# A change to a kernel

A Trainium2 kernel in Tile. Each change is traced through the code before it is run; then its result is given, and at the end why.

## The inputs

From the reference program:

~~~python
D_MODEL = 1024
BATCH = 1
SEQ = 1024
DEPTH = 1
HEAD_DIM = 64
ATTN_HEADS = 8
ATTN_W = ATTN_HEADS * HEAD_DIM
CONV_W = 256
MEM_HEADS = 4
MEM_W = MEM_HEADS * HEAD_DIM
MIX_W = ATTN_W + CONV_W + MEM_W
N_MEM = 256
DILATED_PATTERNS = ((128, 1), (512, 4), (2048, 16))
ROPE_THETA = 500000.0
ROT_DIM = HEAD_DIM // 4
CONV_K = 31
FFN_CONV_K = 3
D_FF = 2816
IN_COLS = 3 * ATTN_W + 2 * CONV_W + MEM_W
SPLITS = (ATTN_W, 2 * ATTN_W, 3 * ATTN_W, 3 * ATTN_W + 2 * CONV_W)
NORM_EPS = 1e-6
NEG_INF = -1e30
kernel_name = "hybrid_dilated_conformer_memory_block"
_drawn_inputs = setup_inputs
def setup_inputs(seed: int = 0) -> dict:
    key = jax.random.key(seed)
    ks = jax.random.split(key, 24)
    f32 = jnp.float32
    def nrm(k, shape, scale):
        return jax.random.normal(k, shape, f32) * scale
    def gain(k, shape):
        return 1.0 + 0.02 * jax.random.normal(k, shape, f32)
    offsets = jax.random.randint(ks[2], (BATCH, 1), 0, 1024, dtype=jnp.int32)
    positions = (jnp.arange(SEQ, dtype=jnp.int32)[None, :] + offsets).astype(jnp.int32)
    return {
        "x": nrm(ks[0], (BATCH, SEQ, D_MODEL), 1.0),
        "mem": nrm(ks[1], (BATCH, N_MEM, D_MODEL), 1.0),
        "positions": positions,
        "mix_norm_g": gain(ks[3], (DEPTH, D_MODEL)),
        "mem_norm_g": gain(ks[4], (DEPTH, D_MODEL)),
        "w_in": nrm(ks[5], (DEPTH, D_MODEL, IN_COLS), D_MODEL ** -0.5),
        "w_mem_kv": nrm(ks[6], (DEPTH, D_MODEL, 2 * MEM_W), D_MODEL ** -0.5),
        "q_norm_g": gain(ks[7], (DEPTH, HEAD_DIM)),
        "k_norm_g": gain(ks[8], (DEPTH, HEAD_DIM)),
        "mq_norm_g": gain(ks[9], (DEPTH, HEAD_DIM)),
        "mk_norm_g": gain(ks[10], (DEPTH, HEAD_DIM)),
        "conv_dw_w": nrm(ks[11], (DEPTH, CONV_K, CONV_W), CONV_K ** -0.5),
        "conv_dw_b": nrm(ks[12], (DEPTH, CONV_W), 0.02),
        "conv_ln_g": gain(ks[13], (DEPTH, CONV_W)),
        "conv_ln_b": nrm(ks[14], (DEPTH, CONV_W), 0.02),
        "w_out": nrm(ks[15], (DEPTH, MIX_W, D_MODEL), MIX_W ** -0.5),
        "ffn_norm_g": gain(ks[16], (DEPTH, D_MODEL)),
        "w_up": nrm(ks[17], (DEPTH, D_MODEL, 2 * D_FF), D_MODEL ** -0.5),
        "ffn_dw_w": nrm(ks[18], (DEPTH, FFN_CONV_K, 2 * D_FF), FFN_CONV_K ** -0.5),
        "ffn_dw_b": nrm(ks[19], (DEPTH, 2 * D_FF), 0.02),
        "w_down": nrm(ks[20], (DEPTH, D_FF, D_MODEL), D_FF ** -0.5),
    }
def setup_inputs(seed=0):
    import zlib
    import numpy as np
    out = dict(_drawn_inputs(seed))
    spreads = {}
    factors = {'mix_norm_g': 7.666,
     'mem_norm_g': 8.0,
     'q_norm_g': 8.0,
     'k_norm_g': 8.0,
     'mq_norm_g': 8.0,
     'mk_norm_g': 8.0,
     'conv_dw_b': 33.774,
     'conv_ln_g': 39.736,
     'conv_ln_b': 43.016,
     'ffn_norm_g': 14.155,
     'ffn_dw_b': 14.051}
    for name, (base, spread) in spreads.items():
        noise = np.random.default_rng([zlib.crc32(name.encode()), seed]).standard_normal(out[name].shape)
        drawn = base * np.exp(spread * noise) if base else spread * noise
        out[name] = __import__('jax').numpy.asarray(drawn.astype(out[name].dtype))
    for name, factor in factors.items():
        out[name] = (out[name] * factor).astype(out[name].dtype)
    return out
~~~

## The kernel

This version passes the check below. Parts that the changes do not touch are left out, as marked.

~~~python
from fractions import Fraction
import numpy as np
import concourse.bass as bass
import concourse.tile as tile
from concourse import mybir
F = mybir.dt.float32
R = mybir.dt.float32r
I32 = mybir.dt.int32
AF = mybir.ActivationFunctionType
OP = mybir.AluOpType
AX = mybir.AxisListType.X
PSUM = bass.MemoryType.PSUM
DRAM = bass.MemoryType.DRAM
S, D = 1024, 1024
NT = S // 128
KT = D // 128
FF = 2816
NF = FF // 128
EPS = 1e-6
MAGIC = 12582912.0
BIG, RAW, SC, TAPS = 16, 4, 2, (0, 3)
ROUNDS = [[4, 5, 0], [1, 6, 7], [2, 3]]
def constants():
# ... lines 24 to 37 left out
    parts = []
# ... lines 39 to 44 left out
    row = np.tile(np.r_[inv, np.array(parts, np.float32)], (128, 1))
    c["small"] = np.concatenate([np.eye(128, dtype=np.float32), row], axis=1)
    return c
class Steps:
    def __init__(self):
        self.kinds, self.left, self.freed, self.work = {}, {}, [], []
    def kind(self, name, pool, count, tag=None, bufs=None):
        self.kinds[name] = pool, tag or name, bufs or count
        self.left[name] = count
    def new(self, name, shape, dtype=F):
        while not self.left[name]:
            yield
        self.left[name] -= 1
        pool, tag, bufs = self.kinds[name]
        return pool.tile(shape, dtype, name=name, tag=tag, bufs=bufs)
    def several(self, n, name, shape, dtype=F):
        tiles = []
        for _ in range(n):
            tiles.append((yield from self.new(name, shape, dtype)))
        return tiles
    def free(self, *names):
        self.freed += names
    def start(self, *work):
        self.work += work
    def tick(self):
        for name in self.freed:
            self.left[name] += 1
        self.freed = []
        done = [w for w in self.work[:] if next(w, self) is self]
        self.work = [w for w in self.work if w not in done]
def block(tc, a, out):
    nc = tc.nc
    pe, act, dve, pool, sp = nc.tensor, nc.scalar, nc.vector, nc.gpsimd, nc.sync
    def f32(ap):
        return ap.bitcast(F)
    def passes(n):
        return [(k, i, j) for k in n for i, j in ((0, 0), (0, 1), (1, 0))]
    def natural(t):
        return t.rearrange("p (q s r) -> p q r s", r=4, s=16)
    def classed(t):
        return t.rearrange("p (q r s) -> p q r s", r=4, s=16)
    cpool = tc.alloc_tile_pool(name="consts", bufs=1)
    dpool = tc.alloc_tile_pool(name="scratch", bufs=1, space=DRAM)
    small = cpool.tile([128, 141], F, name="small")
    ident, inv, tau = small[:, 0:128], small[:, 128:136], small[:, 136:141]
    sp.dma_start(small, a["c_small"])
    identr = cpool.tile([128, 128], R, name="identr")
    dve.tensor_copy(identr, ident)
    expo = cpool.tile([128, 4], F, name="expo")
    pool.memset(expo, -0.5)
    def rsqrt(dst, src, scale):
        pool.tensor_scalar(dst, src, scale, EPS, OP.mult, OP.add)
        pool.tensor_tensor(dst, dst, expo[:, : dst.shape[1]], OP.pow)
    qk_d = [dpool.tile([128, 4, S], F, name=f"qk_d{p}") for p in range(4)]
    v_d = [dpool.tile([S, 4, 128], F, name=f"v_d{c}") for c in range(2)]
    vr_d = [dpool.tile([4, 256, 4, 128], F, name=f"vr_d{c}") for c in range(2)]
    qm_d = dpool.tile([128, 4, S], F, name="qm_d")
    km_d = dpool.tile([128, 4, 256], F, name="km_d")
    vm_d = dpool.tile([256, 4, 128], F, name="vm_d")
    m_d = dpool.tile([128, 8, 2, S], F, name="m_d")
    stored = {}
    def count(key):
        stored[key] = stored.get(key, 0) + 1
    st = Steps()
    psp = tc.alloc_tile_pool(name="psum", bufs=1, space=PSUM)
    for name, n in (("proj", 2), ("turn", 2), ("s", 2), ("o", 1), ("z", 1)):
        st.kind(name, psp, n)
    at = tc.alloc_tile_pool(name="attention", bufs=1, side="right")
    for name, n in (("early", BIG), ("qk", 4), ("prob", 5), ("v", 2), ("pt", 2), ("u", 1), ("mx_part", 2)):
        st.kind(name, at, n, "big", BIG)
    for name, n in (("pairs", 1), ("qe", 1), ("stat", 2), ("z1", 1), ("z2", 1), ("w", 1), ("wd", 1), ("w2", 1),
                    ("rows", 1), ("wc", 1)):
        st.kind(name, at, n)
    masks = at.tile([128, 4, 256], F, name="masks")
    zero = at.tile([128, 1], F, name="zero")
    pool.memset(zero, 0.0)
    mixed, kind_of = {}, {4: "mx_a", 5: "mx_a", 0: "mx_a", 1: "mx_b", 2: "mx_b", 3: "mx_a", 6: "mx_a", 7: "mx_a"}
    def new_mixed(k):
        store = not st.left.get(kind_of[k])
        parts = yield from st.several(2, "mx_part" if store else kind_of[k], [128, S], R)
        return parts, store
    def finish_mixed(k, parts, store):
        if store:
            for i, t in enumerate(parts):
                sp.dma_start(m_d[:, k, i], f32(t))
            st.free("mx_part", "mx_part")
        else:
            mixed[k] = parts
        count(("mixed", k))
    def scores(t, ps, mask, nm, den):
        dve.tensor_tensor_reduce(t, ps, mask, -0.125, 3.0e38, OP.add, OP.min, nm)
        act.activation(t, t, AF.Exp, bias=nm, scale=-1.0, accum_out=den)
    def scores_of(n, blocks):
        probs, waiting = [], []
        for u in range(0, n + 2, 2):
            for x in waiting:
                scores(*x)
            if waiting:
                st.free("s")
                waiting = []
            if u < n:
                if u % 4 == 0:
                    prob = yield from st.new("prob", [128, 4, 256])
                ps = yield from st.new("s", [128, 2, 256])
                for i in range(2):
                    q, ks, mask, nm, den = blocks(u + i)
                    for j in range(2):
                        pe.matmul(ps[:, i], q, ks[j], start=(j == 0), stop=(j == 1))
                    waiting.append((prob[:, u % 4 + i], ps[:, i], mask, nm, den))
                    probs.append(prob[:, u % 4 + i])
                yield
        return probs
    def turned(blocks):
        hl = None
        for g in range(0, 12, 4):
            if g:
                if hl is None:
                    hl = yield from st.several(2, "pt", [128, 8, 128], R)
                hi, lo = (t[:, g - 4 : g] for t in hl)
                act.activation(hi, ps, AF.Copy)
                dve.tensor_tensor(lo, ps, f32(hi), OP.subtract)
                st.free("turn")
            if g < 8:
                ps = yield from st.new("turn", [128, 4, 128])
# ... lines 169 to 172 left out
    def gather(ps, terms):
        n = len(terms)
        for i, (c0, c1, val, pr) in enumerate(terms):
            pe.matmul(ps[:, c0:c1], val, pr, start=(i == 0), stop=(i == n - 1))
    def split_mixed(k, parts, src, cut=slice(None)):
        hi, lo = (t[:, cut] for t in parts)
        act.activation(natural(hi), classed(src), AF.Copy)
        yield
        dve.tensor_tensor(natural(lo), classed(src), f32(natural(hi)), OP.subtract)
    def softmax_weights(stat, probs, order, ready):
        z1 = yield from st.new("z1", [16, 2, 8, 8])
# ... lines 184 to 190 left out
        for g in range(2):
            for b in range(8):
                pe.matmul(ps[0:16, 128 * g + 16 * b : 128 * g + 16 * b + 16], ident[:, 16 * b : 16 * b + 16],
                          stat[:, g], start=True, stop=True)
        yield
        l1 = ps[0:16, 0:128].rearrange("p (b t j) -> p t j b", t=2, j=8)
# ... lines 197 to 235 left out
        yield
        for n, u in enumerate(order):
            pool.tensor_scalar(probs[u], probs[u], wc[:, u : u + 1], 0.0, OP.mult, OP.add)
            if n % SC == SC - 1:
# ... lines 240 to 242 left out
    def head(h):
        p, o = h // 2, h % 2
        while stored.get(("qk", p), 0) < NT:
            yield
        q, k, ks, qc = yield from st.several(4, "qk", [128, S], R)
        sp.dma_start(f32(q), qk_d[p][:, o])
        sp.dma_start(f32(k), qk_d[p][:, 2 + o])
# ... lines 250 to 261 left out
        def blocks(n):
# ... lines 263 to 270 left out
            else:
                if u == 0:
                    st.free("qk", "qe")
                c, r = u // 4, u % 4
                q_ap = qc[:, r, 128 * c : 128 * c + 128]
# ... lines 276 to 278 left out
        probs = yield from scores_of(16, blocks)
        st.free("qk", "qk", "qk")
        if h < 7:
            st.start(head(h + 1))
        ready = [0]
        order = [*range(8), 8, 9, 12, 13, 10, 11, 14, 15]
        st.start(softmax_weights(stat, probs, order, ready))
        while stored.get(("v", h // 4), 0) < NT:
            yield
        vn, vc = yield from st.several(2, "v", [128, NT, 128], R)
        sp.dma_start(f32(vn), v_d[h // 4][:, h % 4].rearrange("(b p) d -> p b d", p=128))
        sp.dma_start(f32(vc), vr_d[h // 4][:, :, h % 4].rearrange("r (c p) d -> p (r c) d", p=128))
# ... lines 291 to 307 left out
        for j in range(4):
# ... lines 309 to 319 left out
            if j != 2:
                st.free(*["prob"] * (1 if j < 2 else 2))
            terms = []
            if j < 2:
# ... lines 324 to 333 left out
            gather(ps, terms)
            st.free("pt", "pt")
            if j == 1 or j == 3:
                st.free("v")
# ... lines 338 to 343 left out
        to, frm = (64, 0) if h % 2 else (0, 64)
# ... lines 345 to 355 left out
    def memory_heads(p):
# ... lines 357 to 369 left out
        parts, store = yield from new_mixed(6 + p)
        for half in range(2):
            pairs = yield from st.new("pairs_m", [128, 512])
            for o in range(2):
                stat = yield from st.new("stat_m", [128, 3, 4])
                def blocks(u):
                    c0 = 512 * half + 128 * u
                    return (qs[o][:, c0 : c0 + 128], [kms[o][:, i] for i in range(2)], zero.to_broadcast([128, 256]),
                            stat[:, 0, u : u + 1], stat[:, 1, u : u + 1])
                prob = yield from scores_of(4, blocks)
                yield
                dve.reciprocal(stat[:, 2], stat[:, 1])
                yield
                for u in range(4):
                    pool.tensor_scalar(prob[u], prob[u], stat[:, 2, u : u + 1], 0.0, OP.mult, OP.add)
                yield
                st.free("stat_m")
                hl = yield from turned([prob[u][:, 128 * k : 128 * k + 128] for k in range(2) for u in range(4)])
                st.free("prob")
                ps = yield from st.new("o", [128, 512])
                gather(ps, [(0, 512, vms[o][:, k], part[:, 4 * k : 4 * k + 4]) for k in range(2) for part in hl])
                st.free("pt", "pt")
                yield
                to, frm = (64, 0) if o else (0, 64)
                dst = pairs[to : to + 64]
                act.activation(dst, ps[frm : frm + 64], AF.Copy)
                yield
                dve.tensor_tensor(dst, ps[to : to + 64], dst, OP.add)
                st.free("o")
            yield
            yield from split_mixed(6 + p, parts, pairs, slice(512 * half, 512 * half + 512))
            st.free("pairs_m")
        st.free("q_m", "km", "vm", "q_m", "km", "vm")
        yield
        finish_mixed(6 + p, parts, store)
        if p == 0:
            st.start(memory_heads(1))
    pw = tc.alloc_tile_pool(name="projections", bufs=1)
    for name, n in (("w_raw", 2), ("w_hi", 8), ("w_lo", 8)):
        st.kind(name, pw, n)
    with tc.tile_pool(name="p1", bufs=1, side="right") as p1:
        for name, n in (("raw", RAW), ("sq", 1), ("s4", 2), ("r4", 2),
                        ("t1", 1), ("t2", 1), ("hl", 2), ("out", 3), ("conv", 3), ("st6", 2), ("mv", 2), ("rv", 2)):
            st.kind(name, p1, n)
        hnT = [[pw.tile([128, 4, KT, 128], R, name=f"hnT{h}{i}") for i in range(2)] for h in range(2)]
        def by_row(src, name):
            t = yield from st.new("early", [128, D])
            sp.dma_start(t, bass.AP(tensor=src.tensor, offset=0, ap=[[0, 128], [1, D]]))
            return t
        class Chunk:
            def __init__(self, src, c0, n=1, step=256):
                self.src, self.c0, self.n, self.step, self.parts = src, c0, n, step, {}
        def load_chunks(chunks):
            for c in chunks:
                w = 256 // c.n
                for k2 in range(KT // 2):
                    raw = yield from st.new("w_raw", [128, 2, 256])
                    for k in range(2):
                        rows = c.src[256 * k2 + 128 * k : 256 * k2 + 128 * k + 128]
                        sp.dma_start(raw[:, k].rearrange("p (n w) -> p n w", n=c.n),
                                     bass.AP(tensor=rows.tensor, offset=rows.offset + c.c0,
                                             ap=[[rows.shape[1], 128], [c.step, c.n], [1, w]]))
                    st.start(split_chunk(c, k2, raw))
                    yield
        def split_chunk(c, k2, raw):
            yield
            yield
            hi = yield from st.new("w_hi", [128, 2, 256], R)
            lo = yield from st.new("w_lo", [128, 2, 256], R)
            act.activation(hi, raw, AF.Copy)
            yield
            pool.tensor_tensor(lo, raw, f32(hi), OP.subtract)
            st.free("w_raw")
            for k in range(2):
                c.parts[2 * k2 + k] = hi[:, k], lo[:, k]
        ss = p1.tile([128, 16], F, name="ss")
        rs = p1.tile([128, 16], F, name="rs")
        def norm_rows(src, g, col, parts, by_class):
            xn = yield from st.new("early", [128, D])
            act.activation(xn, src, AF.Square, accum_out=ss[:, col : col + 1])
            yield
            rsqrt(rs[:, col : col + 1], ss[:, col : col + 1], 1.0 / D)
            yield
            dve.scalar_tensor_tensor(xn, src, rs[:, col : col + 1], g, OP.mult, OP.mult)
            st.free("early")
            yield
            for half in range(2):
                ps = yield from st.new("s", [128, 4, 128])
                for k in range(4):
                    c0 = 128 * (4 * half + k)
                    pe.transpose(ps[:, k], xn[:, c0 : c0 + 128], ident)
                if half:
                    st.free("early")
                st.start(evacuate_rows(ps, col, *(t[:, 4 * half : 4 * half + 4] for t in parts), by_class))
                yield
        def evacuate_rows(ps, col, hi, lo, by_class):
            if by_class:
                ps = ps.rearrange("p k (e s r) -> p (k e) r s", r=4, s=16)
                hi, lo = (t.rearrange("p k (e r s) -> p (k e) r s", r=4, s=16) for t in (hi, lo))
            act.activation(hi, ps, AF.Copy)
            dve.tensor_tensor(lo, ps, f32(hi), OP.subtract)
            st.free("s")
            count(("norm", col))
            yield
        memT = [[], []]
        xs = []
        def load_x():
            for b in range(NT):
                t = yield from st.new("early", [128, D])
                sp.dma_start(t, a["x"][0, 128 * b : 128 * b + 128, :])
                xs.append(t)
                yield
        def norms():
            g = yield from by_row(a["mix_norm_g"], "g_mix")
            for b in range(NT):
                while len(xs) <= b:
                    yield
                yield from norm_rows(xs[b], g, b, [t[:, b % 4] for t in hnT[b // 4]], True)
            st.free("early")
            ms = []
            for t in range(2):
                m = yield from st.new("early", [128, D])
                sp.dma_start(m, a["mem"][0, 128 * t : 128 * t + 128, :])
                ms.append(m)
                for i in range(2):
                    memT[t].append((yield from st.new("early", [128, KT, 128], R)))
            g = yield from by_row(a["mem_norm_g"], "g_mem")
            yield
            yield
            for t in range(2):
                yield from norm_rows(ms[t], g, 8 + t, memT[t], False)
            st.free("early")
        rot_c = p1.tile([128, 8, 16], F, name="rot_c")
        rot_s = p1.tile([128, 8, 16], F, name="rot_s")
        def rotary():
            room = yield from st.new("early", [128, 1024])
            posr, posf = room[0:8, 0:128].bitcast(I32), room[0:8, 128:256]
            posT, ang, ang_h, ang_l = room[:, 256:264], room[:, 264:328], room[:, 328:392], room[:, 392:456]
            tot, sc = (room[:, c : c + 128].rearrange("p (i n) -> p i n", i=2) for c in (456, 584))
            touch = room[:, 712:713]
            sp.dma_start(posr, a["positions"].rearrange("o (b p) -> (o b) p", p=128))
            act.activation(touch, expo[:, 0:1], AF.Sin)
            dve.tensor_copy(posf.rearrange("p (e r s) -> p e r s", e=2, r=4),
                            posr.rearrange("p (e s r) -> p e r s", e=2, r=4))
            ps = yield from st.new("z", [128, 512])
            pe.transpose(ps[:, :8], posf, ident[:8, :8])
            dve.tensor_copy(posT, ps[:, :8])
            st.free("z")
            dve.tensor_tensor(ang.rearrange("p (b f) -> p b f", f=8),
                              posT[:, :, None].to_broadcast([128, 8, 8]),
                              inv[:, None, :].to_broadcast([128, 8, 8]), OP.mult)
            dve.tensor_scalar(ang_l, ang, 4097.0, 0.0, OP.mult, OP.add)
            dve.tensor_tensor(ang_h, ang_l, ang, OP.subtract)
            dve.tensor_tensor(ang_h, ang_l, ang_h, OP.subtract)
            dve.tensor_tensor(ang_l, ang, ang_h, OP.subtract)
            turn = yield from st.new("early", [128, 10, 64])
            whole = yield from st.new("early", [128, 10, 64])
            for i, part in enumerate((ang_h, ang_l)):
                dve.tensor_tensor(turn[:, 5 * i : 5 * i + 5],
                                  part[:, None, :].to_broadcast([128, 5, 64]),
                                  tau[:, :, None].to_broadcast([128, 5, 64]), OP.mult)
            yield
            def fraction(t, w):
                for _ in range(2):
                    dve.tensor_scalar(w, t, MAGIC, MAGIC, OP.add, OP.subtract)
                    dve.tensor_tensor(t, t, w, OP.subtract)
                    yield
            yield from fraction(turn, whole)
            dve.tensor_tensor(turn[:, 0:5], turn[:, 0:5], turn[:, 5:10], OP.add)
            dve.tensor_tensor(turn[:, 1:3], turn[:, 1:3], turn[:, 3:5], OP.add)
            dve.tensor_tensor(turn[:, 1], turn[:, 1], turn[:, 2], OP.add)
            dve.tensor_tensor(tot[:, 0], turn[:, 0], turn[:, 1], OP.add)
            dve.tensor_scalar(tot[:, 1], tot[:, 0], 1.0, 0.25, OP.mult, OP.add)
            yield from fraction(tot, whole[:, 0:2])
            dve.tensor_scalar(tot, tot, -0.5, 0.5, OP.max, OP.min)
            yield
            act.activation(sc, tot, AF.Sin, scale=6.2831845)
            yield
            sin, cos = (sc[:, i].rearrange("p (b f) -> p b f", f=8) for i in range(2))
            pool.tensor_scalar(rot_c[:, :, 0:8], cos, 1.0, 0.0, OP.mult, OP.add)
            pool.tensor_scalar(rot_c[:, :, 8:16], cos, 1.0, 0.0, OP.mult, OP.add)
            pool.tensor_scalar(rot_s[:, :, 0:8], sin, 1.0, 0.0, OP.mult, OP.add)
            pool.tensor_scalar(rot_s[:, :, 8:16], sin, -1.0, 0.0, OP.mult, OP.add)
            st.free("early", "early", "early")
            count("rotary")
        gains = p1.tile([128, 4, 64], F, name="gains")
        cwT = p1.tile([128, 2, 34], F, name="cwT")
        def small_constants():
            for i, g in enumerate(("q_norm_g", "k_norm_g", "mq_norm_g", "mk_norm_g")):
                sp.dma_start(gains[:, i], bass.AP(tensor=a[g].tensor, offset=0, ap=[[0, 128], [1, 64]]))
            cw = yield from st.new("early", [34, 256])
            sp.dma_start(cw[0:31], a["conv_dw_w"][0])
            sp.dma_start(cw[31:32], a["conv_dw_b"])
            sp.dma_start(cw[32:33], a["conv_ln_g"])
            sp.dma_start(cw[33:34], a["conv_ln_b"])
            yield
            yield
            yield
            ps = yield from st.new("z", [128, 2, 256])
            for i in range(2):
                pe.transpose(ps[:, i, :34], cw[:, 128 * i : 128 * i + 128], ident[:34, :34])
            yield
            dve.tensor_copy(cwT, ps[:, :, :34])
            st.free("z", "early")
            for i, m in enumerate(("m1", "m1e", "m2a", "m2b")):
                sp.dma_start(masks[:, i], a["c_" + m])
        def heads(ps, g, rot, dst, key):
            raw = yield from st.new("raw", [128, 4, 64])
            sq = yield from st.new("sq", [128, 4, 64])
            act.activation(raw.rearrange("p h d -> p (h d)"), ps[:, :256], AF.Copy)
            act.activation(sq, raw, AF.Square)
            st.free("proj")
            yield
            s4 = yield from st.new("s4", [128, 4])
            r4 = yield from st.new("r4", [128, 4])
            dve.tensor_reduce(s4, sq, AX, OP.add)
            st.free("sq")
            yield
            rsqrt(r4, s4, 1.0 / 64)
            st.free("s4")
            yield
            for h in range(4):
                dve.scalar_tensor_tensor(raw[:, h], raw[:, h], r4[:, h : h + 1], gains[:, g[h]], OP.mult, OP.mult)
            st.free("r4")
            yield
            if rot is not None:
                while not stored.get("rotary"):
                    yield
                t1 = yield from st.new("t1", [128, 4, 16])
                t2 = yield from st.new("t2", [128, 4, 16])
                c16, s16 = (t[:, rot : rot + 1, :].to_broadcast([128, 4, 16]) for t in (rot_c, rot_s))
                pool.tensor_tensor(t1, raw[:, :, 0:16], c16, OP.mult)
                pool.tensor_tensor(t2, raw[:, :, 0:16], s16, OP.mult)
                pool.tensor_tensor(raw[:, :, 0:8], t1[:, :, 0:8], t2[:, :, 8:16], OP.add)
                pool.tensor_tensor(raw[:, :, 8:16], t1[:, :, 8:16], t2[:, :, 0:8], OP.add)
                st.free("t1", "t2")
            yield
            hl = yield from st.new("hl", [128, 4, 128], R)
            act.activation(hl[:, :, 0:64], raw, AF.Copy)
            yield
            dve.tensor_tensor(hl[:, :, 64:128], raw, f32(hl[:, :, 0:64]), OP.subtract)
            st.free("raw")
            yield
            pt = yield from st.new("turn", [128, 4, 128], R)
            for h in range(4):
                pe.transpose(pt[:, h], hl[:, h], identr)
            st.free("hl")
            yield
            t = yield from st.new("out", [128, 4, 128], R)
            act.activation(t, f32(pt), AF.Copy)
            st.free("turn", "out")
            sp.dma_start(dst, f32(t))
            count(key)
        def values(ps, dst, by_class, key):
            v = yield from st.new("out", [128, 4, 128], R)
            src = ps[:, :256].rearrange("p (h d) -> p h d", d=64)
            act.activation(v[:, :, 0:64], src, AF.Copy)
            yield
            dve.tensor_tensor(v[:, :, 64:128], src, f32(v[:, :, 0:64]), OP.subtract)
            st.free("proj", "out")
            sp.dma_start(dst, f32(v))
            for e, rows in enumerate(by_class):
                sp.dma_start(rows, f32(v[64 * e : 64 * e + 64]))
            count(key)
        def done_qk(p):
            return lambda t, ps: heads(ps, (0, 0, 1, 1), t, qk_d[p][:, :, 128 * t : 128 * t + 128], ("qk", p))
        def done_v(c):
            return lambda t, ps: values(ps, v_d[c][128 * t : 128 * t + 128],
                                        [vr_d[c][:, 32 * t + 16 * e : 32 * t + 16 * e + 16] for e in range(2)], ("v", c))
        def done_qm(t, ps):
            return heads(ps, (2,) * 4, None, qm_d[:, :, 128 * t : 128 * t + 128], "qm")
        def done_km(t, ps):
            return heads(ps, (3,) * 4, None, km_d[:, :, 128 * t : 128 * t + 128], "km")
        def done_vm(t, ps):
            return values(ps, vm_d[128 * t : 128 * t + 128], [], "vm")
# ... lines 645 to 659 left out
        def rows_times(c, done):
            for t in range(NT):
                yield from tile_times([x[:, t % 4] for x in hnT[t // 4]], t, t, c, done, t == NT - 1)
        PAD = 15
        conv_in, conv = {}, {}
        def gated_units(i, c):
# ... lines 666 to 668 left out
            for half in range(2):
                pss = []
                for part in (1, 0):
                    ps = yield from st.new("proj", [128, 512])
                    pss.append(ps)
                    for k, u, v in passes(range(KT)):
                        while k not in c.parts:
                            yield
                        pe.matmul(ps, c.parts[k][u][:, 128 * part : 128 * part + 128],
                                  hnT[half][v][:, :, k],
                                  start=(k == 0 and u == 0 and v == 0), stop=(k == KT - 1 and u == 1))
                        if k % 2 and u == 1 and half and part == 0:
# ... lines 681 to 688 left out
        def gate(ps, sg):
            act.activation(sg, ps, AF.Sigmoid)
            st.free("proj")
            yield
        def gated(i, half, pss, sg):
            dst = conv_in[i][:, PAD + 512 * half : PAD + 512 * half + 512]
            dve.tensor_tensor(natural(dst), classed(pss[1]), classed(sg), OP.mult)
            st.free("proj", "out")
            if half:
                st.start(conv_taps(i))
            yield
        def conv_taps(i):
# ... lines 701 to 703 left out
            for k in range(31):
                src, w = conv_in[i][:, k : k + S], cwT[:, i, k : k + 1]
                if k == 0:
                    dve.tensor_scalar(acc, src, w, cwT[:, i, 31:32], OP.mult, OP.add)
                else:
                    dve.scalar_tensor_tensor(acc, src, w, acc, OP.mult, OP.add)
                for _ in range(1 + (k % 3 < TAPS[i])):
                    yield
            st.free("conv")
            count("conv")
            if i:
                st.start(conv_norm(0, "z"), conv_norm(1, "turn"))
        def conv_norm(first, kind):
            for b in range(first, NT, 2):
                cut = slice(128 * b, 128 * b + 128)
                ps = yield from st.new(kind, [128, 256])
                for i in range(2):
                    pe.transpose(ps[:, 128 * i : 128 * i + 128], conv[i][:, cut], ident)
                yield
                st6 = yield from st.new("st6", [128, 6])
                mv = yield from st.new("mv", [128, 2])
                rv = yield from st.new("rv", [128, 1])
                xh = yield from st.new("raw", [128, 256])
                dve.bn_stats(st6, ps)
                dve.bn_aggr(mv, st6)
                rsqrt(rv, mv[:, 1:2], 1.0)
                yield
                dve.tensor_scalar(xh, ps, mv[:, 0:1], rv, OP.subtract, OP.mult)
                st.free("st6", "mv", "rv")
                yield
                for i in range(2):
                    pe.transpose(ps[:, 128 * i : 128 * i + 128], xh[:, 128 * i : 128 * i + 128], ident)
                st.free("raw")
                yield
                for i in range(2):
                    act.activation(conv[i][:, cut], ps[:, 128 * i : 128 * i + 128], AF.Identity,
                                   scale=cwT[:, i, 32:33], bias=cwT[:, i, 33:34])
                st.free(kind)
                count("conv_norm")
            if first == 0:
                while stored["conv_norm"] < NT:
                    yield
                for i in range(2):
                    yield
                    act.activation(conv[i], conv[i], AF.Silu)
                    parts, store = yield from new_mixed(4 + i)
                    act.activation(parts[0], conv[i], AF.Copy)
                    yield
                    dve.tensor_tensor(parts[1], conv[i], f32(parts[0]), OP.subtract)
                    st.free("conv")
                    finish_mixed(4 + i, parts, store)
        w_in, w_kv = a["w_in"][0], a["w_mem_kv"][0]
        first = [Chunk(w_in, 0, 2, 512), Chunk(w_in, 1024)]
        kv = [Chunk(w_kv, 0), Chunk(w_kv, 256)]
        glu = [Chunk(w_in, 1536 + 128 * i, 2, 256) for i in range(2)]
        qk = [None] + [Chunk(w_in, 128 * p, 2, 512) for p in range(1, 4)]
        v1, qm = Chunk(w_in, 1280), Chunk(w_in, 2048)
        def projections():
            yield from rows_times(first[0], done_qk(0))
            yield from gated_units(0, glu[0])
            yield from gated_units(1, glu[1])
            st.start(head(0))
            yield from rows_times(first[1], done_v(0))
            for c, done in zip(kv, (done_km, done_vm)):
                for t in range(2):
                    yield from tile_times(memT[t], 8 + t, t, c, done, t == 1)
            for _ in range(4):
                st.free("early")
            yield from rows_times(qk[1], done_qk(1))
            yield from rows_times(v1, done_v(1))
            yield from rows_times(qk[2], done_qk(2))
            yield from rows_times(qk[3], done_qk(3))
            yield from rows_times(qm, done_qm)
        chunks = [first[0], *glu, first[1], *kv, qk[1], v1, qk[2], qk[3], qm]
        st.start(load_x(), norms(), load_chunks(chunks), rotary(), small_constants())
        for _ in projections():
            st.tick()
        pw.release()
        xpool = tc.alloc_tile_pool(name="resid", bufs=1)
        x_sb = [xpool.tile([128, D], F, name=f"x{b}") for b in range(NT)]
        p2 = tc.alloc_tile_pool(name="p2", bufs=1)
        for name, n in (("wo_raw", 1), ("wo_hi", 4), ("wo_lo", 4), ("mx_a", 6)):
            st.kind(name, p2, n)
        wo = {}
        def load_out(ks):
            for k in ks:
                raw = yield from st.new("wo_raw", [128, D])
                sp.dma_start(raw, a["w_out"][0, 128 * k : 128 * k + 128, :])
                st.start(split_out(k, raw))
        def split_out(k, raw):
            yield
            yield
            hi = yield from st.new("wo_hi", [128, D], R)
            lo = yield from st.new("wo_lo", [128, D], R)
            act.activation(hi, raw, AF.Copy)
            yield
            pool.tensor_tensor(lo, raw, f32(hi), OP.subtract)
            st.free("wo_raw")
            wo[k] = hi, lo
        def load_mixed(k):
            while not stored.get(("mixed", k)) or not st.left.get(kind_of[k]):
                if k in mixed:
                    return
                yield
            if k in mixed:
                return
            parts = []
            for part in range(2):
                t = yield from st.new(kind_of[k], [128, S], R)
                sp.dma_start(f32(t), m_d[:, k, part])
                parts.append(t)
            mixed[k] = parts
        def out_projection(ks):
            for k in ks:
                while k not in wo or k not in mixed or not stored.get(("mixed", k)):
                    yield
            for t in range(NT):
                for half in range(2):
                    ps = yield from st.new("proj", [128, 512])
                    for n, (k, i, j) in enumerate(passes(ks)):
                        pe.matmul(ps, mixed[k][i][:, 128 * t : 128 * t + 128], wo[k][j][:, 512 * half : 512 * half + 512],
                                  start=(n == 0), stop=(n == 3 * len(ks) - 1))
                        if n % 6 == 5 and n < 3 * len(ks) - 1:
                            yield
                    st.start(add_out(ps, x_sb[t][:, 512 * half : 512 * half + 512]))
                    yield
            for k in ks:
                st.free("wo_hi", "wo_lo", kind_of[k], kind_of[k])
        def add_out(ps, dst):
            dve.tensor_tensor(dst, ps, dst, OP.add)
            st.free("proj")
            yield
        def out_projections():
            for ks in ROUNDS:
                yield from out_projection(ks)
        def load_resid():
            for b in range(NT):
                sp.dma_start(x_sb[b], a["x"][0, 128 * b : 128 * b + 128, :])
                yield
        st.start(load_out(sum(ROUNDS, [])), *(load_mixed(k) for k in (4, 5, 0, 1, 2, 3, 6, 7)), load_resid())
        main = out_projections()
        while stored.get("qm", 0) < NT or not stored.get(("mixed", 5)):
            next(main)
            st.tick()
    p2b = tc.alloc_tile_pool(name="p2b", bufs=1)
    for name, n in (("mx_b", 4), ("q_m", 2), ("km", 2), ("vm", 2), ("pairs_m", 1), ("stat_m", 2)):
        st.kind(name, p2b, n)
    st.start(memory_heads(0))
    for _ in main:
        st.tick()
    st.tick()
    for p in (p2b, p2):
        p.release()
    at.release()
    psp.release()
    with (
        tc.tile_pool(name="p3", bufs=1, reuse_waits="tile") as p3,
        tc.tile_pool(name="p3r", bufs=1, reuse_waits="tile", side="right") as p3r,
        tc.tile_pool(name="ps3", bufs=1, space=PSUM, reuse_waits="tile") as ps3,
    ):
        g_ffn = p3.tile([128, D], F, name="g_ffn")
        sp.dma_start(g_ffn, bass.AP(tensor=a["ffn_norm_g"].tensor, offset=0, ap=[[0, 128], [1, D]]))
        fw = p3.tile([2 * NF, 4, 128], F, name="fw", tag="y", bufs=4)
        sp.dma_start(fw[:, 0:3], a["ffn_dw_w"][0].rearrange("k (t p) -> t k p", p=128))
        sp.dma_start(fw[:, 3], a["ffn_dw_b"].rearrange("o (t p) -> (o t) p", p=128))
        fwT = p3.tile([128, 4, 2 * NF], F, name="fwT")
        ps = ps3.tile([128, 4, 128], F, name="ps_n", tag="n", bufs=2)
# ... lines 871 to 873 left out
        hT = [p3r.tile([128, NT, KT, 128], R, name=f"hT{i}") for i in range(2)]
        ss2 = p3.tile([128, NT], F, name="ss2")
        for t in range(NT):
            xn = p3.tile([128, D], F, name="xn2", tag="y", bufs=4)
            col = ss2[:, t : t + 1]
            act.activation(xn, x_sb[t], AF.Square, accum_out=col)
            rsqrt(col, col, 1.0 / D)
            dve.scalar_tensor_tensor(xn, x_sb[t], col, g_ffn, OP.mult, OP.mult)
            for half in range(2):
                ps = ps3.tile([128, 4, 128], F, name="ps_n", tag="n", bufs=2)
# ... lines 884 to 889 left out
        def up(ct):
            raw = p3.tile([128, KT, 128], F, name="up_raw", tag="up_raw", bufs=2)
            sp.dma_start(raw, a["w_up"][0][:, 128 * ct : 128 * ct + 128].rearrange("(k p) c -> p k c", p=128))
            w = [p3.tile([128, KT, 128], R, name=nm, tag=nm, bufs=2) for nm in ("up_hi", "up_lo")]
            act.activation(w[0], raw, AF.Copy)
            pool.tensor_tensor(w[1], raw, f32(w[0]), OP.subtract)
            ps = ps3.tile([128, S], F, name="ps_up", tag="up", bufs=2)
# ... lines 897 to 900 left out
            y = p3.tile([128, S], F, name="y", tag="y", bufs=4)
# ... lines 902 to 906 left out
        def gated(ct):
            fg = up(ct)
            act.activation(fg, fg, AF.Silu)
            fu = up(NF + ct)
            dve.tensor_tensor(fg, fg, fu, OP.mult)
            hi, lo = (p3.tile([128, S], R, name=nm, tag=nm, bufs=4) for nm in ("g_hi", "g_lo"))
            act.activation(hi, fg, AF.Copy)
            dve.tensor_tensor(lo, fg, f32(hi), OP.subtract)
            return hi, lo
        def down_weights(ct):
            raw = p3.tile([128, D], F, name="dn_raw", tag="dn_raw", bufs=2)
            sp.dma_start(raw, a["w_down"][0, 128 * ct : 128 * ct + 128, :])
            w = [p3.tile([128, D], R, name=nm, tag=nm, bufs=3) for nm in ("dn_hi", "dn_lo")]
            act.activation(w[0], raw, AF.Copy)
            pool.tensor_tensor(w[1], raw, f32(w[0]), OP.subtract)
            return w
        def down(gs, cts, last):
            ws = [down_weights(ct) for ct in cts]
            for t in range(NT):
                for half in range(2):
                    ps = ps3.tile([128, 512], F, name="ps_dn", tag="dn", bufs=2)
                    for n, (k, i, j) in enumerate(passes(range(len(cts)))):
                        pe.matmul(ps, gs[k][i][:, 128 * t : 128 * t + 128], ws[k][j][:, 512 * half : 512 * half + 512],
                                  start=(n == 0), stop=(n == 3 * len(cts) - 1))
                    dst = x_sb[t][:, 512 * half : 512 * half + 512]
                    dve.tensor_tensor(dst, ps, dst, OP.add)
                if last:
                    sp.dma_start(out[128 * t : 128 * t + 128, :], x_sb[t])
        before = None
        for c in range(NF // 2):
            cts = [2 * c, 2 * c + 1]
            gs = [gated(ct) for ct in cts]
            if before:
                down(*before, False)
            before = (gs, cts)
        down(*before, True)
    xpool.release()
    dpool.release()
    cpool.release()
def kernel(**inputs):
# ... lines 947 to 949 left out
    arrays.update({"c_" + name: np.ascontiguousarray(x) for name, x in constants().items()})
    nc = bacc.Bacc("TRN2", target_bir_lowering=False, num_devices=1)
    aps = {
        name: nc.dram_tensor(name, x.shape, mybir.dt.from_np(x.dtype), kind="ExternalInput").ap()
        for name, x in arrays.items()
    }
    out = nc.dram_tensor("out", (S, D), F, kind="ExternalOutput").ap()
    with tile.TileContext(nc, schedule_with_timeline_sim=True) as tc:
        block(tc, aps, out)
    r = run_bass_kernel_spmd(nc, [arrays], core_ids=[0])
    return r.results[0]["out"].reshape(1, S, D)
~~~

## The check

Each version is built for the chip and then run in the instruction-level simulator with its race detector on. The run must end, and the outputs must be finite and agree with the reference within bounds. A version can fail by a data race, a semaphore race, a deadlock, NaN or inf, wrong values, a read of memory that it has not written, or a refusal by the build. The simulator fills memory that was never written with NaN and refuses most reads of bytes that still belong to an earlier tile. Tile gives a tile its slot at its first write; tiles of one tag take their slots in the order in which the code first writes them, while other ready work may be reordered; a deadlock over slots is found when the kernel is built.

## Change 1, to the kernel above

~~~diff
--- before.py
+++ after.py
@@ -110,7 +110,7 @@
     for name, n in (("proj", 2), ("turn", 2), ("s", 2), ("o", 1), ("z", 1)):
         st.kind(name, psp, n)
     at = tc.alloc_tile_pool(name="attention", bufs=1, side="right")
-    for name, n in (("early", BIG), ("qk", 4), ("prob", 5), ("v", 2), ("pt", 2), ("u", 1), ("mx_part", 2)):
+    for name, n in (("early", BIG), ("x", 3), ("qk", 4), ("prob", 5), ("v", 2), ("pt", 2), ("u", 1), ("mx_part", 2)):
         st.kind(name, at, n, "big", BIG)
     for name, n in (("pairs", 1), ("qe", 1), ("stat", 2), ("z1", 1), ("z2", 1), ("w", 1), ("wd", 1), ("w2", 1),
                     ("rows", 1), ("wc", 1)):
@@ -444,14 +444,14 @@
                 c.parts[2 * k2 + k] = hi[:, k], lo[:, k]
         ss = p1.tile([128, 16], F, name="ss")
         rs = p1.tile([128, 16], F, name="rs")
-        def norm_rows(src, g, col, parts, by_class):
+        def norm_rows(src, kind, g, col, parts, by_class):
             xn = yield from st.new("early", [128, D])
             act.activation(xn, src, AF.Square, accum_out=ss[:, col : col + 1])
             yield
             rsqrt(rs[:, col : col + 1], ss[:, col : col + 1], 1.0 / D)
             yield
             dve.scalar_tensor_tensor(xn, src, rs[:, col : col + 1], g, OP.mult, OP.mult)
-            st.free("early")
+            st.free(kind)
             yield
             for half in range(2):
                 ps = yield from st.new("s", [128, 4, 128])
@@ -473,18 +473,21 @@
             yield
         memT = [[], []]
         xs = []
-        def load_x():
-            for b in range(NT):
-                t = yield from st.new("early", [128, D])
+        def load_x(first, n):
+            for b in range(first, first + n):
+                t = yield from st.new("x", [128, D])
                 sp.dma_start(t, a["x"][0, 128 * b : 128 * b + 128, :])
                 xs.append(t)
-                yield
         def norms():
             g = yield from by_row(a["mix_norm_g"], "g_mix")
+            for i, name in enumerate(("q_norm_g", "k_norm_g", "mq_norm_g", "mk_norm_g")):
+                sp.dma_start(gains[:, i], bass.AP(tensor=a[name].tensor, offset=0, ap=[[0, 128], [1, 64]]))
+            yield
+            st.start(rotary())
             for b in range(NT):
                 while len(xs) <= b:
                     yield
-                yield from norm_rows(xs[b], g, b, [t[:, b % 4] for t in hnT[b // 4]], True)
+                yield from norm_rows(xs[b], "x", g, b, [t[:, b % 4] for t in hnT[b // 4]], True)
             st.free("early")
             ms = []
             for t in range(2):
@@ -496,18 +499,20 @@
             g = yield from by_row(a["mem_norm_g"], "g_mem")
             yield
             yield
+            st.start(small_constants())
             for t in range(2):
-                yield from norm_rows(ms[t], g, 8 + t, memT[t], False)
+                yield from norm_rows(ms[t], "early", g, 8 + t, memT[t], False)
             st.free("early")
         rot_c = p1.tile([128, 8, 16], F, name="rot_c")
         rot_s = p1.tile([128, 8, 16], F, name="rot_s")
+        room = at.tile([128, 1024], F, name="room", tag="big", bufs=BIG)
+        st.left["early"] -= 1
+        sp.dma_start(room[0:8, 0:128].bitcast(I32), a["positions"].rearrange("o (b p) -> (o b) p", p=128))
         def rotary():
-            room = yield from st.new("early", [128, 1024])
             posr, posf = room[0:8, 0:128].bitcast(I32), room[0:8, 128:256]
             posT, ang, ang_h, ang_l = room[:, 256:264], room[:, 264:328], room[:, 328:392], room[:, 392:456]
             tot, sc = (room[:, c : c + 128].rearrange("p (i n) -> p i n", i=2) for c in (456, 584))
             touch = room[:, 712:713]
-            sp.dma_start(posr, a["positions"].rearrange("o (b p) -> (o b) p", p=128))
             act.activation(touch, expo[:, 0:1], AF.Sin)
             dve.tensor_copy(posf.rearrange("p (e r s) -> p e r s", e=2, r=4),
                             posr.rearrange("p (e s r) -> p e r s", e=2, r=4))
@@ -555,8 +560,6 @@
         gains = p1.tile([128, 4, 64], F, name="gains")
         cwT = p1.tile([128, 2, 34], F, name="cwT")
         def small_constants():
-            for i, g in enumerate(("q_norm_g", "k_norm_g", "mq_norm_g", "mk_norm_g")):
-                sp.dma_start(gains[:, i], bass.AP(tensor=a[g].tensor, offset=0, ap=[[0, 128], [1, 64]]))
             cw = yield from st.new("early", [34, 256])
             sp.dma_start(cw[0:31], a["conv_dw_w"][0])
             sp.dma_start(cw[31:32], a["conv_dw_b"])
@@ -775,7 +778,7 @@
             yield from rows_times(qk[3], done_qk(3))
             yield from rows_times(qm, done_qm)
         chunks = [first[0], *glu, first[1], *kv, qk[1], v1, qk[2], qk[3], qm]
-        st.start(load_x(), norms(), load_chunks(chunks), rotary(), small_constants())
+        st.start(load_x(0, 1), load_chunks(chunks), norms(), load_x(1, 7))
         for _ in projections():
             st.tick()
         pw.release()
~~~

### Trace

1. Hunks in order.
 - Kinds line: adds `("x", 3)`, tag `"big"`, `BIG` = 16 slots.
 - `norm_rows`: gains a `kind` argument, and `st.free("early")` for the source becomes `st.free(kind)`.
 - `load_x(first, n)`: takes from kind `x` and drops its per-tile yield.
 - `norms`: issues the four `gains` DMAs, yields, and starts `rotary()`. It passes `"x"` or `"early"` to `norm_rows`, and starts `small_constants()` before the memory rows.
 - `room`: made by `at.tile(..., tag="big", bufs=BIG)` at set-up, with `st.left["early"] -= 1` and the positions DMA moved there.
 - `small_constants`: loses the gains DMAs.
 - `st.start`: now runs `load_x(0, 1), load_chunks(chunks), norms(), load_x(1, 7)`.

2. Kind `x`. `st.kind` gives tag `"big"` and `left["x"]` = 3. `at.tile` for `room` uses the same tag and the same 16 slots. Each x tile is [128, 1024] fp32, 4096 bytes per partition, equal to the largest of the other `big` tiles, such as `prob` [128, 4, 256]. No slot grows and no slot is added, so no space sum is needed.

3. Order of `xs`. In tick 1, `load_x(0, 1)` runs first. `left["x"]` is 3, so `st.new` does not yield; x0 is loaded and appended, and the generator ends. `load_chunks` loads its first raw weights. `norms` takes g_mix, issues the gains and yields. `load_x(1, 7)` then takes x1 and x2, finds `left["x"]` = 0 and yields. Can a later row arrive under the wrong index? Only one generator appends after x0, over b = 1..7, so `xs[b]` is row b. `while len(xs) <= b: yield` covers the rows not yet loaded.

4. Circulation of `x`. For b = 0, `norm_rows` runs Square, rsqrt, then `dve.scalar_tensor_tensor(xn, src, ...)`, and frees `"x"`. The next `tick` raises `left["x"]` to 1 and `load_x(1, 7)` takes x3. A middle trip, b = 4, frees one and admits x7. By b = 7 there have been eight takes and eight frees. The last read of each x tile is traced before its free, so the successor's first write has no need of a later instruction.

5. The `early` ledger. It starts at 16 and `room` takes it to 15 by hand. `turn` and `whole` take two more, and rotary still ends with `st.free("early", "early", "early")`, for those two and `room`. g_mix is freed after the eight rows, each xn at `if half`, each ms through `kind`, g_mem at the end, and cw with `"z"`. The four memT tiles are freed in `projections`. Every take has its free.

6. Live `big` tiles. Could x and `early` together exceed 16 slots in a way that blocks? During the x rows the live tiles are at most 3 x, room, turn, whole, g_mix, and one or two xn: nine. In the memory phase they are ms 2, memT 4, g_mem 1, xn up to 2 and cw 1: ten, or thirteen if rotary still holds three. Both are under 16, and lower than a loader allowed to take all eight x rows from `early`. So no first write waits on a later release here. When head 0 begins, `early` should be down to the memT tiles plus any memory-row remainder, which step 9 dates.

7. `room` and its first reads. The DMA writes `room[0:8, 0:128]` as int32 before any tick. `dve.tensor_copy` reads `posr`, the same bytes in the same dtype, to make `posf` in `room[0:8, 128:256]`. `posT` is written from PSUM; `ang` and the rest are written before they are read; `touch` is written from `expo`. Is any byte read that the DMA used to supply elsewhere? The same slice serves, and Tile orders the copy behind the DMA through the tile. `rotary` sees `room` by closure; it exists before `st.start`.

8. `gains` and `rotary` start. The tile `gains` is created after `norms` is defined but before the first tick, so the closure finds it. Its DMAs are traced in tick 1. The first reader, `gains[:, g[h]]` in `heads`, needs a projection of normed rows and so comes after the first evacuation. Rotary enters `self.work` during tick 2 and first runs in tick 3. Readers of `rot_c` wait in `while not stored.get("rotary")`. The loop of `tick` walks a copy, `self.work[:]`, and then filters the current list, so the appended generator is kept.

9. Late `small_constants`: can `cwT` or `masks` be read, in traced order, before they are written? This is the serious question, since no counter guards them.
 Let T be the tick in which row 7 starts its second `evacuate_rows`. At T+1 the evacuation counts ("norm", 7), and `norms` returns, takes ms, memT and g_mem without waiting, and yields. T+2 is the second yield. At T+3 `st.start(small_constants())` runs. At T+4 cw is loaded; T+5 and T+6 yield. At T+7 `"z"` is taken and the transposes issue. At T+8 `dve.tensor_copy(cwT, ...)` is traced, then the four mask DMAs.
 `"z"` has one buffer. Rotary takes and frees it within its first run, and `conv_norm(0, "z")` comes only after the taps.

10. The consumer side. `tile_times` is partly left out; the use of `hnT` makes its tile 7 follow row 7's evacuation, about T+2 at the earliest. `gated_units` (also partly left out) then fills two `proj` buffers for half 0. There are two in all, and half 1 can proceed only when `gate` and `gated` free them, each in a tick after it is started, with the free taking effect a tick later.
 A lean count is: tile 7's proj at T+2, half 0 filled by about T+4, its frees effective near T+7, half 1 filled near T+9. Then `gated` with `half` true starts `conv_taps(0)`, which runs near T+11. That follows T+8. Any further yield in the hidden lines delays the taps more.
 `masks` is wanted by head 0, started only after both `gated_units`, so it is later still. The margin comes from ticks and not from a counter, but it is positive on this count.

11. Correction to step 6's last remark. Memory rows 8 and 9 run from T+3 with a few ticks per row, so xn, ms and g_mem are freed around the gated units, before head 0 has its q and k from DRAM. The memT tiles stay, held by the unchanged frees in `projections`. The head phase therefore adds no `x` or `room` tile to its occupancy. The delay of cw ends about T+9, also before head 0.

12. Engine neighbours. On the SP queue the positions load now leads, followed by x0, weights, g_mix, gains, x1 and x2. Their slots are fresh, so none of these loads holds up the queue for a release. The Trainium skill's DMA page says that one queue does not order completions. Each reader here reads the very tile a DMA wrote, and Tile gives it a completion wait. No added instruction has a new operand type; the `[[0, 128], [1, 64]]` source is a broadcast read into a plain SBUF destination.

13. Weighing. The riskiest new access is the read of `cwT` in `conv_taps`, now that its writer starts after the x rows. It is closed by `dve.tensor_copy(cwT, ps[:, :, :34])` being traced near T+8, ahead of the second-half `gated` that starts the taps. `masks` has a wider margin. Ledgers balance, `big` occupancy falls in the early phase, and `room`, `gains` and `xs` are written before they are read. No fault ranks above these closed questions. The forecast is a pass, with the remaining doubt on the hidden yield counts.

Verdict before the run: it passes the check (chance of passing: 88 in 100).

### Result

The version passed the check.

## Why change 1 passed

A near version read memory that it had not written, or went out of bounds:

~~~text
RuntimeError: Attempt to read data for sbuf tensor gains_103 (id: 20) accessed memory that's uninitialized
~~~

From that version to this one:

~~~diff
--- before.py
+++ after.py
@@ -481,4 +481,6 @@
         def norms():
             g = yield from by_row(a["mix_norm_g"], "g_mix")
+            for i, name in enumerate(("q_norm_g", "k_norm_g", "mq_norm_g", "mk_norm_g")):
+                sp.dma_start(gains[:, i], bass.AP(tensor=a[name].tensor, offset=0, ap=[[0, 128], [1, 64]]))
             yield
             st.start(rotary())
@@ -559,6 +561,4 @@
         cwT = p1.tile([128, 2, 34], F, name="cwT")
         def small_constants():
-            for i, g in enumerate(("q_norm_g", "k_norm_g", "mq_norm_g", "mk_norm_g")):
-                sp.dma_start(gains[:, i], bass.AP(tensor=a[g].tensor, offset=0, ap=[[0, 128], [1, 64]]))
             cw = yield from st.new("early", [34, 256])
             sp.dma_start(cw[0:31], a["conv_dw_w"][0])
~~~

The spot that the near version got wrong is the read of `gains[:, g[h]]` in `heads`. No counter guards it, unlike `rot_c`, which waits on `stored.get("rotary")`. Its write must therefore be traced before the first `heads` reaches that line. The rule comes from the code and the language: dependences follow traced order, so a read traced before its write has no write to wait for.

Here the four `gains` DMAs stand before the first `yield` of `norms`, so they are traced in tick 1, ahead of any normed row and any projection. In the kernel before the change they were protected because `small_constants()` was in the first `st.start`.

The near version kept them in `small_constants`, now started only after all eight rows. Each `norm_rows` has five yields, so at least 40 yields pass first, while tile 0 can be projected and reach `heads` much sooner. Its message, uninitialized `gains_103`, names the tile but not the reader; the reader is likely the `dve.scalar_tensor_tensor` in `heads`.

`cwT` and `masks` did move late, but they are first wanted by `conv_taps` and head 0, after all of `rows_times(first[0], ...)`.

On a chip. No chip run of this version is shown, and a pass in the simulator leaves that open.

The trace in hindsight. Step 8 decided it: the `gains` DMAs are traced in tick 1 and their first reader needs a normed row. Step 12 is false in "the positions load now leads": `sp.dma_start(small, a["c_small"])` is issued earlier on that queue. This changes nothing in the finding.

Recounted and holding: three `x` tiles, x7 admitted by b = 4, at most thirteen live `big` tiles before head 0, and the copy into `cwT` at T+8. Step 10's T+2 to T+11 rested on the left-out `tile_times` and `gated_units`. The pass settles that open doubt for this build: `cwT` and `masks` were written in time.

To carry over. When a helper that loads several constants is started later, find the first reader of each constant separately. One that no counter guards must have its load traced before that reader, as `gains` must before the first `heads`.
